# A change to a kernel

A Trainium2 kernel in Tile. Each change is traced through the code before it is run; then its result is given, and at the end why.

## The inputs

From the reference program:

~~~python
D_MODEL = 1024
BATCH = 1
SEQ = 1024
DEPTH = 2
N_A_LAYERS = DEPTH // 2
N_B_LAYERS = DEPTH - N_A_LAYERS
SSM_WIDTH = D_MODEL
GROUP = 16
N_GROUPS = SSM_WIDTH // GROUP
STATE = 64
DT_MIN = 1e-3
DT_MAX = 1e-1
N_HEADS = 16
HEAD_DIM = D_MODEL // N_HEADS
ATTN_WIDTH = N_HEADS * HEAD_DIM
Q_BLOCK = 128
EPS = 1e-6
GRID_W = 64
CTX_LEN = 256
NORM_EPS = 1e-6
ROPE_BASE = 10000.0
NEG_INF = -1e30
A_HEADS = 8
A_KV_HEADS = 2
A_HEAD_DIM = 64
WINDOW = 128
A_BLOCK = 128
B_WIDTH = 512
B_GROUPS = 4
B_CHUNK = 128
C_HEADS = 8
C_Q_LORA = 384
C_KV_LORA = 256
C_NOPE = 64
C_ROPE = 32
C_V = 64
C_BLOCK = 128
D_WIDTH = 512
D_CONV = 3
N_EXPERTS = 16
EXPERT_FF = 1024
EC_FACTOR = 2
A_Q_W = A_HEADS * A_HEAD_DIM
A_KV_W = A_KV_HEADS * A_HEAD_DIM
EVEN_CTX_COLS = 2 * A_KV_W
EVEN_IN = EVEN_CTX_COLS + A_Q_W + 2 * B_WIDTH
EVEN_OUT = A_Q_W + B_WIDTH
ODD_CTX_COLS = C_KV_LORA + C_ROPE
ODD_IN = ODD_CTX_COLS + C_Q_LORA + 3 * D_WIDTH
ODD_OUT = C_HEADS * C_V + D_WIDTH
N_ODD = DEPTH // 2
def setup_inputs(seed=0):
    out = dict(first_inputs(seed))
    for name, value in second_inputs(seed + 1).items():
        if name != "x":
            out[name + "_2"] = value
    return out
def setup_inputs(seed=0):
    import zlib
    import numpy as np
    out = dict(_drawn_inputs(seed))
    spreads = {}
    factors = {'a_norm_g': 8.0,
     'a_mod_b': 6.313,
     'a_A_re': 8.0,
     'a_b_glu': 8.0,
     'kv_norm_g': 8.0,
     'kv_mod_b': 8.0,
     'k_norm_g': 8.0,
     'b_norm_g': 8.0,
     'b_mod_b': 5.692,
     'q_norm_g': 8.0,
     'ctx_2': 3.312,
     'mod_b_2': 3.663,
     'norm2_g_2': 3.68,
     'ev_sink_2': 64.0,
     'ev_sgu_norm_g_2': 22.418,
     'ev_sgu_b_2': 11.843,
     'od_q_norm_g_2': 8.0,
     'od_w_uq_2': 3.658,
     'od_kv_norm_g_2': 8.0,
     'od_conv_w_2': 3.23}
    for name, (base, spread) in spreads.items():
        noise = np.random.default_rng([zlib.crc32(name.encode()), seed]).standard_normal(out[name].shape)
        drawn = base * np.exp(spread * noise) if base else spread * noise
        out[name] = jnp.asarray(drawn.astype(out[name].dtype))
    for name, factor in factors.items():
        out[name] = (out[name] * factor).astype(out[name].dtype)
    return out
~~~

## The kernel

This version passes the check below. Parts that the changes do not touch are left out, as marked.

~~~python
import math
from contextlib import ExitStack
import numpy as np
import concourse.bass as bass
import concourse.tile as tile
from concourse import mybir
F32 = mybir.dt.float32
F32R = mybir.dt.float32r
BF16 = mybir.dt.bfloat16
I32 = mybir.dt.int32
U32 = mybir.dt.uint32
AF = mybir.ActivationFunctionType
OP = mybir.AluOpType
AX = mybir.AxisListType
PSUM = bass.MemoryType.PSUM
DRAM = bass.MemoryType.DRAM
P = 128
D = 1024
KT = D // P
SEQ = 1024
NT = SEQ // P
CTX = 256
NCT = CTX // P
EPS = 1e-6
NEG = -1e30
GROUPS = 64
PAIRS = 32
STEP = 8
CHUNKS = SEQ // STEP
HEADS = 16
HD = 64
NEXP = 16
# ... lines 33 to 39 stand in the diff
    i = np.arange(P)
    cst[:, CI_ID:CI_ID + P] = np.eye(P, dtype=f)
    cst[:, CI_REV:CI_REV + P] = np.eye(P, dtype=f)[:, ::-1]
    caus = np.where(i[None, :] <= i[:, None], f(0), f(NEG))
    prev = np.where(i[None, :] >= i[:, None], f(0), f(NEG))
# ... lines 45 to 50 stand in the diff
        n = rot // 4
        inv = f(10000.0) ** (-np.arange(n, dtype=f) / f(n))
        ang = np.concatenate([row[:, None] * inv, col[:, None] * inv], -1).astype(f)
        c, s = np.cos(ang).astype(f), np.sin(ang).astype(f)
        return np.stack([np.concatenate([c, c], -1), np.concatenate([-s, s], -1)], 0)
    return {"k_cst": cst, "k_caus": caus, "k_prev": prev,
            "k_rope64": rope(64), "k_rope32": rope(32)}
class Act:
    def __init__(self, pool, n, nk=KT, name="a", bufs=2):
        self.pool, self.n, self.nk, self.name, self.bufs = pool, n, nk, name, bufs
        self.hi, self.lo = {}, {}
    def group(self, g):
        if g not in self.hi:
            w = min(512, self.n - g * 512)
            bufs = self.bufs if w == 512 else 1
            for part, tag in ((self.hi, "h"), (self.lo, "l")):
                part[g] = self.pool.tile([P, self.nk, w], F32R, name=f"{self.name}{tag}{w}", bufs=bufs)
        return self.hi[g], self.lo[g]
    def span(self, k, m, cnt):
        hi, lo = self.group(m // 4)
        c = slice(m % 4 * P, (m % 4 + cnt) * P)
        return hi[:, k, c], lo[:, k, c]
class ActK:
    def __init__(self, pool, n):
# ... lines 75 to 81 left out
class Sink:
    def __init__(self, pool, bufs, then):
        self.pool, self.bufs, self.then = pool, bufs, then
    def pair(self):
        return self.pool.tile([P, 2, D], F32, name="xin", bufs=self.bufs)
class Net:
    def __init__(self, ctx, tc, a, out):
        self.ctx, self.tc, self.nc, self.a, self.out = ctx, tc, tc.nc, a, out
        self.cp = self.pool("cst", 1)
        self.sm = self.pool("sm", 2)
# ... lines 92 to 119 left out
    def pool(self, name, bufs, space=None, ctx=None, side=None):
# ... lines 121 to 126 left out
    def load_consts(self):
        nc, cp = self.nc, self.cp
        self.cst = cp.tile([P, CI_END], F32, name="cst")
        nc.sync.dma_start(self.cst, self.a["k_cst"])
        self.id = self.cst[:, CI_ID:CI_ID + P]
        self.rev = self.cst[:, CI_REV:CI_REV + P]
        self.pick = self.cst[:, CI_PICK:CI_PICK + 1]
        self.idb = cp.tile([P, P], BF16, name="idb")
        self.nc.vector.tensor_copy(self.idb, self.id)
# ... lines 136 to 151 left out
    def columns(self, specs, name):
        nc = self.nc
        rows = sum(s[1].shape[0] for s in specs)
        src = self.col_source()
        at, r = {}, 0
        for key, ap in specs:
            k, w = ap.shape
# ... lines 159 to 161 left out
        ps = self.psC.tile([P, 512], F32, name="pC")
        nc.tensor.transpose(ps[:, :rows], src[:rows, :], self.id[:rows, :rows])
# ... lines 164 to 166 left out
    def rstd(self, ssq, n, width, name="rstd", bufs=2):
        nc = self.nc
        v = self.sm.tile([P, 16], F32, name="rs_v")
        nc.vector.tensor_scalar(v[:, :n], ssq, 1.0 / width, EPS, op0=OP.mult, op1=OP.add)
        r = self.sm.tile([P, 16], F32, name=name, bufs=bufs)
        nc.gpsimd.tensor_tensor(r[:, :n], v[:, :n], self.mhalf[:, :n], OP.pow)
        return r[:, :n]
    def load_w(self, W, c0, n):
        return [t for k in range(0, W.shape[0] // P, 2) for t in self.load_w2(W, k, c0, n)]
    def load_w2(self, W, k, c0, n):
        nc = self.nc
        kk = min(2, W.shape[0] // P - k)
# ... lines 179 to 182 left out
        nc.scalar.activation(hi[:, :kk, :n], raw[:, :kk, :n], AF.Copy)
# ... lines 184 to 187 left out
        mm(ps, lhsT=lh, rhs=rh, start=first, stop=False)
        mm(ps, lhsT=lh, rhs=rl, start=False, stop=False)
        return mm(ps, lhsT=ll, rhs=rh, start=False, stop=last)
# ... lines 191 to 215 left out
    def split(self, hi, lo, src):
        self.nc.scalar.activation(hi, src, AF.Copy)
        self.nc.vector.tensor_tensor(lo, src, hi.bitcast(F32), OP.subtract)
    def rms(self, tiles):
        n = len(tiles)
        ssq = self.sm.tile([P, 4], F32, name="ssq")
        for j in range(n):
            junk = self.sm.tile([P, D], BF16, name="junk", bufs=1)
            self.nc.scalar.activation(junk, tiles[j], AF.Square, accum_out=ssq[:, j:j + 1])
        return self.rstd(ssq[:, :n], n, D)
    def norm_steps(self, pool, pair, gs, sh, hT, m0):
        nc = self.nc
        rows = []
        def scale():
            t = pair() if callable(pair) else pair
# ... lines 231 to 234 left out
        def turn(k):
            ps = self.psT.tile([P, 512], F32, name="pT").rearrange("p (i c) -> p i c", i=2)
            h = pool.tile([P, 2, 2 * P], F32, name="htmp", bufs=2)
            for i in range(2):
                for j in range(2):
                    nc.tensor.transpose(ps[:, i, j * P:(j + 1) * P], rows[j][:, (k + i) * P:(k + i + 1) * P], self.id)
            nc.vector.tensor_scalar(h[:, 0], ps[:, 0], gs[:, k:k + 1], sh[:, k:k + 1], op0=OP.mult, op1=OP.add)
            nc.scalar.activation(h[:, 1], ps[:, 1], AF.Identity, scale=gs[:, k + 1:k + 2], bias=sh[:, k + 1:k + 2])
            hi, lo = hT.span(slice(k, k + 2), m0, 2)
            self.split(hi, lo, h)
        return [scale] + [lambda k=k: turn(k) for k in range(0, hT.nk, 2)]
    def load_pair(self, sink, src, t0):
        t = sink.pair()
        self.nc.sync.dma_start(t, src.rearrange("(t p) d -> p t d", p=P)[:, t0:t0 + 2])
        return t
    def to_T(self, pool, rows, kr, hT, m0, k, gs=None, sh=None):
# ... lines 251 to 253 left out
        ps = self.psT.tile([P, 512], F32, name="pT")
        for j in range(cnt):
            nc.tensor.transpose(ps[:, j * P:(j + 1) * P], rows[j][:, kr * P:(kr + 1) * P], self.id)
        src = ps[:, :w]
# ... lines 258 to 266 left out
    def mod_steps(self, W, vecs, part, use):
# ... lines 268 to 273 left out
        def step(q):
            rest()
            c0 = part * D + q * P
            acc = self.mp.tile([P, 2, P], F32, name="macc", bufs=3)
            for h in range(2):
                raw = self.mp.tile([P, 4, P], F32, name="mraw", bufs=2)
                nc.sync.dma_start(raw, W[h * 512:(h + 1) * 512, c0:c0 + P].rearrange("(k p) c -> p k c", p=P))
                for i, v in enumerate(vecs):
                    t = self.mp.tile([P, 4, P], F32, name="mprod")
                    G(t, raw, v[:, 4 * h:4 * h + 4, None].to_broadcast([P, 4, P]), OP.mult)
# ... lines 284 to 295 left out
    def mod_entry(self, out, q, blocks, sel, bias, gain):
        nc = self.nc
        nv, n = len(blocks), len(blocks[0])
        ps = self.mod_psum()[:, :nv * n].rearrange("p (v n) -> p v n", v=nv)
# ... lines 300 to 302 left out
        wide = lambda t: t[:, None, q:q + n].to_broadcast([P, nv, n])
# ... lines 304 to 310 left out
    def mod_row(self, nv, bias, name, gain=None):
        nc = self.nc
        d = self.dram.tile([1, nv, D], F32, name=name)
        n = nv * KT
        box = {}
        def use(q, blocks, sel):
# ... lines 317 to 320 left out
            if q + len(blocks[0]) == KT:
                ps = self.mod_psum()
                nc.tensor.transpose(ps[:n, :P], t[:, :nv].rearrange("p v k -> p (v k)"), self.id)
# ... lines 324 to 327 left out
    def start_a(self, pool, space, rows, W, hT):
# ... lines 329 to 331 left out
        gate_d, gate = self.mod_row(1, c["bA"][:, 16:24], "gateA")
        self.gateA = gate_d[:, 0]
        mod = a["a_mod_w"][0].rearrange("(k p) (v d) -> p k v d", p=P, d=D)
        v32 = pool.tile([P, KT, 32], F32, name="v32")
        nc.vector.tensor_copy(v32, self.sc[:, :, None].to_broadcast([P, KT, 32]))
# ... lines 337 to 344 left out
        rn = self.rstd(ssq, NT, D)
        def scale(k):
            nc.vector.tensor_tensor(rows[k], rows[k], rn[:, :, None].to_broadcast([P, NT, P]), OP.mult)
        acc = [self.psA.tile([P, 2, 512], F32, name="pA") for _ in range(2)]
        w, box = [], {}
        def fetch(k):
# ... lines 351 to 354 left out
            def load(t, i, n):
                for v in range(2):
                    self.started = nc.sync.dma_start(t[:, :, v], mod[:, i:i + n, v, k * P:(k + 1) * P]).ins
            if k < KT - 1:
                load(half, 0, KT)
            else:
                load(half[:, :4], 0, 4)
                with self.tc.issue_after(self.started):
# ... lines 363 to 372 left out
            nc.scalar.activation(box[k], ps[:, :2 * P], AF.Copy)
        def columns(k):
            ps = self.psT.tile([P, 512], F32, name="pT")
            for v in range(2):
                nc.tensor.matmul(ps[:, v:v + 1], lhsT=box[k][:, v * P:(v + 1) * P], rhs=self.pick, start=True, stop=True)
# ... lines 378 to 382 left out
        for k in range(KT):
# ... lines 384 to 386 left out
            for g in range(2):
                ps = self.psT.tile([P, 512], F32, name="pT")
                for j in range(4):
                    nc.tensor.transpose(ps[:, j * P:(j + 1) * P], rows[k][:, 4 * g + j], self.id)
# ... lines 391 to 404 left out
        self.later("gateA", self.mod_steps(a["a_mod_w"][0], [self.sc], 2, gate))
        u = space[:, :2048].rearrange("p (g j c) -> p g j c", g=16, c=16)
        for m in range(0, NT, 2):
            nc.scalar.activation(u[:, :, m:m + 2], acc[m // 4][:, m % 4 // 2].rearrange("p (j g c) -> p g j c", j=2, c=16), AF.Copy)
        return w, u
    def mods_b(self):
# ... lines 411 to 419 left out
        gate_d, gate = self.mod_row(1, c["bB"][:, 16:24], "gateB")
        self.gateB = gate_d[:, 0]
        for key, part, use in (("B", 1, gs), ("B", 0, sh), ("gateB", 2, gate)):
# ... lines 423 to 441 left out
    def bcast_row(self, pool, d, name, bufs=1):
# ... lines 443 to 445 left out
    def load_rows(self, pool, src, t0, n, name="xin", bufs=4):
# ... lines 447 to 453 left out
    def cmul(self, pool, outr, outi, xr, xi, yr, yi, shape, shared=False):
# ... lines 455 to 472 left out
        src = tp.tile([PAIRS, 3, P], F32, name="s5src")
# ... lines 474 to 487 left out
        ps = self.psC.tile([P, 512], F32, name="pC")
# ... lines 489 to 543 left out
    def s5_in_tables(self, tp, ep, pin, bb):
        nc = self.nc
        def step(q):
            ex = ep.tile([P, 2, 4, STEP, 16], F32, name="ex", bufs=2)
            shp = [P, 4, STEP, 16]
# ... lines 549 to 561 left out
    def s5_out_tables(self, tp, pw, bb):
# ... lines 563 to 584 left out
        def step(q):
            cc, dv, bz = box["cc"], box["dv"], box["bz"][q // 4 % 2]
            ca = tp.tile([P, 2, 4, STEP + 1, 16], F32, name="ca", bufs=1)
            shp = [P, 4, STEP + 1, 16]
# ... lines 589 to 611 left out
    def layer_a(self, x_d, follow):
# ... lines 613 to 653 left out
        for half in range(2):
            if half:
                w = self.load_w(a["a_w_in"][0], 512, 512)
            for nb in (2 * half, 2 * half + 1):
# ... lines 658 to 674 left out
                if nb % 2 == 0:
                    S = state()
# ... lines 677 to 734 left out
    def resid_out(self, xT, W, segs, sink):
        nc = self.nc
        with ExitStack() as ctx:
            rp = self.pool("res", 1, ctx=ctx)
# ... lines 739 to 786 left out
    def s5_scan(self, pool, S, w):
# ... lines 788 to 790 left out
        def step(dst, src, m):
            for eng, q, tag in ((self.nc.vector, slice(0, cut), "v"), (self.nc.gpsimd, slice(cut, S.shape[2]), "g")):
                d, s = dst[:, :, q], src[:, :, q]
                shp = list(d.shape)
# ... lines 795 to 811 left out
    def s5_out(self, op, cb, U_d, S, y_d):
        nc = self.nc
        def load(name, src, shape, bufs=1):
# ... lines 815 to 820 left out
        st = S[:, :, cb % 4 * 4:cb % 4 * 4 + 4, 0:CHUNKS]
        if cb < 4:
            st = load("s_in", st, [P, 2, 4, CHUNKS])
# ... lines 824 to 839 left out
        for hf in range(2):
            sl = slice(hf * 512, (hf + 1) * 512)
# ... lines 842 to 847 left out
    def softmax_rows(self, pool, parts, p, rsum, scale=1.0, sink=None):
        nc = self.nc
        n = len(parts)
        st = pool.tile([P, 4], F32, name="st", bufs=8)
# ... lines 852 to 866 left out
    def pv_steps(self, pool, ps_, kts, v, done):
# ... lines 868 to 871 left out
        def av(kt):
# ... lines 873 to 875 left out
            with ExitStack() as order:
                for s in range(2):
                    mm = nc.tensor.matmul(box["acc"][s * 64:(s + 1) * 64, c], lhsT=v(kt, s), rhs=pt[s][:, c],
                                          start=(kt == 0), stop=(kt == last))
                    if s == 0:
                        self.tc.add_manual_dep(mm.ins, copies[1].ins.name, mybir.DependencyInfo(
# ... lines 882 to 932 left out
        ps = self.psT.tile([P, 512], F32, name="pT")
# ... lines 934 to 953 left out
    def layer_b(self, x_d, o_d, hp, hctx, follow):
# ... lines 955 to 960 left out
        fp = self.pool("fB", 1, ctx=fctx)
# ... lines 962 to 996 left out
        def plain(W, nb, hT, dst, hook=None):
# ... lines 998 to 1050 left out
    def forget(self, pool, hT, F_d):
# ... lines 1052 to 1059 left out
        for j in range(2):
            ps = self.psC.tile([P, 512], F32, name="pC")
            sl = slice(j * 512, (j + 1) * 512)
# ... lines 1063 to 1074 left out
        nc.scalar.activation(hi, e, AF.Copy, scale=-1.0)
# ... lines 1076 to 1078 left out
    def fox_units(self, kp, pools, q_d, k_d, v_d, zb_d, F_d, oT):
        nc = self.nc
        vals, keys, qs = {}, {}, {}
# ... lines 1082 to 1085 left out
        def prep(hp_, b):
# ... lines 1087 to 1092 left out
            def kstep():
                if b == 0:
                    vals[hp_] = kp.tile([P, NT, P], F32, name="vp", bufs=2)
# ... lines 1096 to 1127 left out
        def near(hp_, t, pl, rs):
            nk = (t + 1) * P
            S = self.psA.tile([P, 2, 512], F32, name="pA")
# ... lines 1131 to 1133 left out
            st = pools[0].tile([P, 4], F32, name="st", bufs=8)
# ... lines 1135 to 1139 left out
        def far(hp_, s, t, pl, rs):
            nk = (t + 1) * P
            S = self.psA.tile([P, 2, 512], F32, name="pA").rearrange("p a b -> p (a b)")
# ... lines 1143 to 1190 left out
    def window_units(self, ap_, q_d, cat_d, kh, kl, v, sk):
# ... lines 1192 to 1207 left out
        def scores(t, h, pl, st):
# ... lines 1209 to 1213 left out
            S = self.psA.tile([P, 2, 512], F32, name="pA").rearrange("p a b -> p (a b)")
# ... lines 1215 to 1243 left out
        for t in range(TT):
            pl, box = ([], []), {}
            def start(box=box):
                box["st"] = ap_.tile([P, 3, 8], F32, name="stE", bufs=4)
            def sums(box=box):
                st = box["st"]
# ... lines 1250 to 1265 left out
    def even_layer(self, m, x_d, c_d, xo_d, co_d, hp, hctx, follow):
# ... lines 1267 to 1296 left out
        def evq(m, cnt, ps):
            for j in range(cnt):
# ... lines 1299 to 1303 left out
                else:
                    nc.scalar.activation(qt, src, AF.Copy)
# ... lines 1306 to 1315 left out
        nc.sync.dma_start(sg, a["ev_sgu_norm_g_2"][0:1].to_broadcast([P, 512]))
# ... lines 1317 to 1320 left out
        for g in range(4):
            nc.tensor.transpose(pt[:, g * P:(g + 1) * P], ws[:, g], self.id)
        nc.scalar.activation(wsT.rearrange("p g q -> p (g q)"), pt, AF.Copy)
        def evv(m, cnt, ps):
            for j in range(cnt):
# ... lines 1326 to 1329 left out
                st = self.sm.tile([P, 4], F32, name="lnst", bufs=4)
                nc.scalar.activation(vt, ps[:, j], AF.Gelu_apprx_tanh, accum_out=st[:, 0:1])
                nc.vector.tensor_scalar(st[:, 0:1], st[:, 0:1], 1.0 / 512, None, op0=OP.mult)
                nc.vector.tensor_scalar(vt, vt, st[:, 0:1], None, op0=OP.subtract)
                sq = self.sm.tile([P, D], BF16, name="junk", bufs=1)
                nc.scalar.activation(sq[:, :512], vt, AF.Square, accum_out=st[:, 1:2])
                r = self.rstd(st[:, 1:2], 1, 512, name="lnr", bufs=4)
# ... lines 1337 to 1340 left out
                for g in range(4):
                    c = slice(g * P, (g + 1) * P)
# ... lines 1343 to 1348 left out
        def evkv(m, cnt, ps):
            m = last[m]
            for j in range(cnt):
# ... lines 1352 to 1358 left out
                nc.scalar.activation(v[:, t], ps[:, j, 128:256].rearrange("p (h d) -> p h d", d=HD), AF.Copy)
            done = m + cnt
            if done % 4 == 0 or done == TT:
                t0 = (done - 1) // 4 * 4
                w = (done - t0) * P
                for g in range(2):
                    pt = self.psT.tile([P, 512], F32, name="pT")
                    for t in range(t0, done):
                        nc.tensor.transpose(pt[:, (t - t0) * P:(t - t0 + 1) * P],
                                            kst[:, t % 4, g].rearrange("p u d -> p (u d)"), self.id)
# ... lines 1369 to 1374 left out
        def turn_cat(t0, cnt):
            rows = []
            def load():
                for j in range(cnt):
                    r = (self.whi, self.wlo)[j % 2].tile([P, D], F32, name=("whi", "wlo")[j % 2])
# ... lines 1380 to 1382 left out
        with ExitStack() as ctx:
            ap_ = self.pool("aE", 1, ctx=ctx)
            sk = ap_.tile([P, 2, 8], F32, name="sink")
            nc.sync.dma_start(sk[:, 0], a["ev_sink_2"][0:1].to_broadcast([P, 8]))
# ... lines 1387 to 1405 left out
    def mla_units(self, kp, pools, q_d, k_d, v_d, o_d):
# ... lines 1407 to 1410 left out
        src, keys, qs = {}, {}, {}
# ... lines 1412 to 1417 left out
        def turn(hp_, s, nm, dst, t0, cnt):
            ps = self.psT.tile([P, 512], F32, name="pT")
            for j in range(cnt):
                nc.tensor.transpose(ps[:HW, j * P:(j + 1) * P], src[hp_][nm][:, t0 + j, s], self.id)
            self.split(dst[0], dst[1], ps[:HW, :cnt * P])
# ... lines 1423 to 1443 left out
        def scores(hp_, s, t, pl, rs):
            b, j = divmod(t, 4)
            q, k = qs[hp_, s, b], keys[hp_, s]
            S = self.psA.tile([P, 2, 512], F32, name="pA").rearrange("p a b -> p (a b)")
            S2 = self.psT.tile([P, 512], F32, name="pT")
            c = slice(j * P, (j + 1) * P)
# ... lines 1450 to 1455 left out
        def weigh(rs, box):
            box["r"] = pools[0].tile([P, 512], F32, name="oto", bufs=2)
            nc.scalar.activation(box["r"], self.down(rs, 4), AF.Copy)
# ... lines 1459 to 1482 left out
    def odd_layer(self, m, x_d, c_d, xo_d, follow):
# ... lines 1484 to 1503 left out
        with ExitStack() as c2:
# ... lines 1505 to 1507 left out
            def evc(b, ps):
                nc.scalar.activation(u[:, b], ps.rearrange("p a b -> p (a b)"), AF.Copy)
# ... lines 1510 to 1524 left out
        rp = self.pool("rO", 1, ctx=rctx, side="right")
        kvp = self.pool("kvO", 1, ctx=kvctx, side="right")
        kvT, qT = Act(kvp, NTOK, 2, "kv"), Act(rp, SEQ, 3, "q")
        kr = kvp.tile([P, TT, RO], F32, name="kr")
        rt = rp.tile([P, 2, NT, RO], F32, name="ropeO")
        for i in range(2):
            nc.sync.dma_start(rt[:, i], a["k_rope32"][i].rearrange("(t p) d -> p t d", p=P))
        with ExitStack() as c2:
            ep = self.pool("eO", 1, ctx=c2)
            def low_rank(width, dst, gcol, tag):
                nk = width // P
                def fn(m0, cnt, ps):
                    sq = ep.tile([P, width], F32, name="lsq", bufs=1)
                    ss = self.sm.tile([P, 4], F32, name="lss")
# ... lines 1539 to 1542 left out
                    for j in range(cnt):
                        t = ep.tile([P, width], F32, name="lrow", bufs=3)
                        nc.scalar.activation(t, ps[:, j, 0:width], AF.Copy, scale=r[:, j:j + 1])
                        rows.append(t)
                    for k in range(nk):
                        pt = self.psT.tile([P, 512], F32, name="pT")
                        for j in range(cnt):
                            nc.tensor.transpose(pt[:, j * P:(j + 1) * P], rows[j][:, k * P:(k + 1) * P], self.id)
                        h = ep.tile([P, 2 * P], F32, name="lh", bufs=2)
                        nc.vector.tensor_scalar(h[:, :cnt * P], pt[:, :cnt * P], gcol[:, k:k + 1], None, op0=OP.mult)
                        hi, lo = dst.span(k, m0, cnt)
# ... lines 1554 to 1568 left out
        with kvctx:
            ep = self.pool("uO", 1, ctx=kvctx, side="right")
            for nb in range(2):
                def evk(m0, cnt, ps, nb=nb):
                    for j in range(cnt):
# ... lines 1574 to 1576 left out
                        nc.scalar.activation(kt[:, :, 0:NO], kv[:, :, 0:NO], AF.Copy)
                        nc.vector.tensor_copy(kt[:, :, NO:], kr[:, t, None, :].to_broadcast([P, 4, RO]))
                        nc.sync.dma_start(k_d[t, :, nb * 4:(nb + 1) * 4], kt)
                        vt = ep.tile([P, 4, NO], F32, name="vt", bufs=3)
                        nc.scalar.activation(vt, kv[:, :, NO:], AF.Copy)
# ... lines 1582 to 1585 left out
        with ExitStack() as c2:
            ep = self.pool("vO", 1, ctx=c2, side="right")
            self.rate = (0, 0)
            for nb in range(2):
# ... lines 1590 to 1592 left out
                def evq(m0, cnt, ps, nb=nb):
                    for j in range(cnt):
# ... lines 1595 to 1597 left out
                        nc.scalar.activation(qt[:, :, 0:NO], q4[:, :, 0:NO], AF.Copy)
# ... lines 1599 to 1620 left out
    def router(self, rp, wr, mv):
        nc = self.nc
        src = self.sm.tile([P, P], F32, name="colsrc", bufs=1)
        for i, key in enumerate(("gs2", "sh2")):
            nc.sync.dma_start(src[i * KT:(i + 1) * KT], mv[key][0].rearrange("(k p) -> k p", p=P))
        ps = self.psC.tile([P, 512], F32, name="pC")
        nc.tensor.transpose(ps[:, :2 * KT], src[:2 * KT], self.id[:2 * KT, :2 * KT])
        cols = rp.tile([P, 2, KT], F32, name="rcols", bufs=2)
        nc.vector.tensor_copy(cols.rearrange("p a b -> p (a b)"), ps[:, :2 * KT])
        w = [rp.tile([P, KT, NEXP], F32, name=f"rw{i}", bufs=2) for i in range(2)]
        for i in range(2):
            nc.vector.tensor_tensor(w[i], wr, cols[:, i, :, None].to_broadcast([P, KT, NEXP]), OP.mult)
        ones = rp.tile([P, P], F32, name="rones")
        nc.gpsimd.memset(ones, 1.0)
        ps = self.psC.tile([P, 512], F32, name="pC")
        for k in range(KT):
            nc.tensor.matmul(ps[:, :NEXP], lhsT=ones, rhs=w[1][:, k], start=(k == 0), stop=(k == KT - 1))
        add = rp.tile([P, NEXP], F32, name="radd", bufs=2)
        nc.vector.tensor_copy(add, ps[:, :NEXP])
        return w[0], add
    def route_steps(self, rp, pair, t0, router, affine, af, h_d, put, spare):
        nc = self.nc
        hold = {}
        rows = [pair[:, j] for j in range(2)]
        def start():
            hold["r"] = self.rms(rows)
        def logits(k):
            if k == 0:
                hold["pl"] = self.psC.tile([P, 512], F32, name="pC")
            pt = self.psT.tile([P, 512], F32, name="pT")
            for i in range(2):
                for j in range(2):
                    nc.tensor.transpose(pt[:, (2 * i + j) * P:(2 * i + j + 1) * P],
                                        rows[j][:, (k + i) * P:(k + i + 1) * P], self.id)
            ht = rp.tile([P, 512], F32, name="h2t", bufs=2)
            if k % 4:
                nc.vector.tensor_copy(ht, pt)
            else:
                nc.scalar.activation(ht, pt, AF.Copy)
            for i in range(2):
                for j in range(2):
                    nc.tensor.matmul(hold["pl"][:, j * NEXP:(j + 1) * NEXP], lhsT=ht[:, (2 * i + j) * P:(2 * i + j + 1) * P],
                                     rhs=router[0][:, k + i], start=(k + i + j == 0), stop=(k + i + j == KT))
        def soft():
            A = af[:, t0:t0 + 2]
            st = self.sm.tile([P, 2, 2], F32, name="rmx")
            for j in range(2):
                nc.vector.scalar_tensor_tensor(A[:, j], hold["pl"][:, j * NEXP:(j + 1) * NEXP], hold["r"][:, j:j + 1],
                                               router[1], op0=OP.mult, op1=OP.add)
            nc.vector.tensor_reduce(st[:, 0], A, AX.X, OP.max, negate=True)
# ... lines 1671 to 1681 stand in the diff
            wide = lambda v: v[:, None, :].to_broadcast([P, 2, D])
            if spare:
                for j, t in enumerate(rows):
                    for v, op in ((r[:, j:j + 1].to_broadcast([P, D]), OP.mult), (gs, OP.mult), (sh, OP.add)):
                        nc.gpsimd.tensor_tensor(t, t, v, op)
            else:
                for j, t in enumerate(rows):
                    nc.vector.scalar_tensor_tensor(t, t, r[:, j:j + 1], gs, op0=OP.mult, op1=OP.mult)
                nc.vector.tensor_tensor(pair, pair, wide(sh), OP.add)
            nc.sync.dma_start(h_d.rearrange("(t p) d -> p t d", p=P)[:, t0:t0 + 2], pair)
        return [start] + [lambda k=k: logits(k) for k in range(0, KT, 2)] + [soft, norm]
    def top(self, fp, rp, work, rows, cap, tag):
        nc = self.nc
        vals = fp.tile([rows, cap], F32, name="tv" + tag)
        idx = fp.tile([rows, cap], U32, name="ti" + tag)
        work = [work, rp.tile([P, 512], F32, name="h2t", bufs=2)[:work.shape[0], :work.shape[1]]]
        n = cap // 8
        c = [slice(r * 8, r * 8 + 8) for r in range(n)]
        for r in range(n + 1):
            if r < n:
                nc.vector.max(vals[:, c[r]], work[r % 2])
            if r:
                nc.vector.max_index(idx[:, c[r - 1]], vals[:, c[r - 1]], work[(r - 1) % 2])
            if r + 1 < n:
# ... lines 1706 to 1711 stand in the diff
        halves = w.shape[0] == NEXP
        n = 2 * cap if halves else cap
        gate = fp.tile([n, NEXP], F32, name="gt" + tag)
        idx = fp.tile([n, NEXP], I32, name="ix" + tag)
        if halves:
            v, fi = self.top(fp, rp, w, NEXP, cap, tag)
            both = fp.tile([NEXP, 2, 2, cap], F32, name="bh" + tag)
            nc.vector.tensor_copy(both[:, 0], v[:, None, :].to_broadcast([NEXP, 2, cap]))
            for i in range(2):
                nc.vector.tensor_scalar(both[:, 1, i], fi, 2.0, float(i), op0=OP.mult, op1=OP.add)
            ps = self.psT.tile([P, 512], F32, name="pT")
            for i in range(2):
                nc.tensor.transpose(ps[:n, i * NEXP:(i + 1) * NEXP], both[:, i].rearrange("e h c -> e (h c)"),
                                    self.id[:NEXP, :NEXP])
# ... lines 1726 to 1741 stand in the diff
        nc.vector.tensor_tensor(mk, s[:, 0, 0:16], rv[:, 0], OP.is_ge)
        nc.vector.tensor_tensor(gate, s[:, 0, 0:16], rv[:, 0], OP.max)
# ... lines 1744 to 1750 stand in the diff
        key = lambda k: f"{layer}{k}"
        with ExitStack() as ctx:
            fp = self.pool("ff", 1, ctx=ctx, side="right")
            rctx = ExitStack()
            rp = self.pool("rt", 1, ctx=rctx, side="right")
            wr = fp.tile([P, KT, NEXP], F32, name="wr")
# ... lines 1757 to 1764 stand in the diff
                wc = fp.tile([NEXP, CTX], F32, name="wkc")
            self.require(key("gs2"), key("sh2"))
            rows = {}
            def affine(v):
                if v not in rows:
                    rows[v] = [self.bcast_row(rp, m[v][k], k + "b") for k in ("gs2", "sh2")]
                return rows[v]
            routers = [self.router(rp, wr, mv) for mv in m[:1 if c_d is None else 2]]
# ... lines 1773 to 1787 stand in the diff
            ep = self.pool("fe", 1, ctx=ctx)
            ring = [(raw_pool, "fraw", nraw)] * nraw + [(self.wraw, "wraw", 3)] * 3
            turn, tiles = [0], []
            extra = {} if c_d is not None else dict(zip((7, 14, 15, 27), ("g", "gt0", "gt1", "y")))
            self.require(key("gate2"))
            m5 = self.bcast_row(ep, m[0]["gate2"], "m5")
            if c_d is not None:
                m5c = ep.tile([2 * CCAP, 512], F32, name="m5c")
                for i in range(2):
                    nc.sync.dma_start(m5c[i * CCAP:(i + 1) * CCAP],
                                      m[1]["gate2"][0:1, i * 512:(i + 1) * 512].to_broadcast([CCAP, 512]))
                half_rows = lambda d: d.rearrange("t (h c) -> (t h) c", h=2)
            def wtile(W, k):
                i = len(tiles)
                tiles.append(k)
                if i in extra:
                    raw = ep.tile([P, D], F32, name=extra[i], bufs=2 if extra[i] == "y" else 1)
                else:
                    pool, name, bufs = ring[turn[0] % len(ring)]
                    turn[0] += 1
                    raw = pool.tile([P, D], F32, name=name, bufs=bufs)
                nc.sync.dma_start(raw, W[k * P:(k + 1) * P])
                hi = self.whi.tile([P, D], F32R, name="whi")
                lo = self.wlo.tile([P, D], F32R, name="wlo")
                if len(early) < layer:
                    early.append(k)
                    nc.scalar.activation(hi, raw, AF.Copy)
                    nc.gpsimd.tensor_tensor(lo, raw, hi.bitcast(F32), OP.subtract)
                elif out is not None and len(tiles) > 46 * KT and k in (0, 2, 5):
                    nc.scalar.activation(hi, raw, AF.Copy)
                    nc.gpsimd.tensor_tensor(lo, raw, hi.bitcast(F32), OP.subtract)
                elif len(early) < 4 + layer:
                    early.append(k)
                    nc.scalar.activation(hi, raw, AF.Copy, scale=one)
# ... lines 1822 to 1827 left out
            nc.vector.tensor_scalar(one, idx[:, 0:1], 0, None, op0=OP.is_ge)
            def matT(rows, xt):
                for b in range(2):
                    ps = self.psT.tile([P, 512], F32, name="pT")
                    for j in range(4):
                        k = 4 * b + j
                        nc.tensor.transpose(ps[:, j * P:(j + 1) * P], rows[:, k * P:(k + 1) * P], self.id)
                    sl = slice(4 * b, 4 * b + 4)
                    self.split(xt[0][:, sl].rearrange("p k s -> p (k s)"), xt[1][:, sl].rearrange("p k s -> p (k s)"), ps)
            def matTc(rows, xc):
                ps = self.psT.tile([P, 512], F32, name="pT")
                n = 2 * CCAP
                for k in range(4):
                    nc.tensor.transpose(ps[:, k * n:(k + 1) * n], rows[:, k * P:(k + 1) * P], self.id[:n, :n])
                nc.scalar.activation(xc.rearrange("p (h k) s -> p k h s", h=2),
                                     ps[:, :4 * n].rearrange("p (k h s) -> p k h s", k=4, h=2), AF.Copy)
            chain = []
            def product(W, xt, xc, hook=None):
                with ExitStack() as order:
                    if chain:
                        order.enter_context(self.tc.issue_after(chain[-1]))
# ... lines 1849 to 1851 left out
                    for k in range(KT):
# ... lines 1853 to 1856 left out
                        for n in range(2):
                            c = slice(n * 512, (n + 1) * 512)
                            last = self.mm3(ps[:, n], xt[0][:, k], xt[1][:, k], hi[:, c], lo[:, c], k == 0, k == KT - 1)
                cs = None
                if xc is not None:
                    with self.tc.issue_after(last.ins):
# ... lines 1863 to 1867 left out
                    chain.append(last.ins)
                    cs = ep.tile([2 * CCAP, 512], F32, name="cs", bufs=2)
                    nc.scalar.activation(cs, pc[64:128], AF.Copy)
# ... lines 1871 to 1873 left out
            def fetch(e):
                xs = ep.tile([P, D], F32, name="xs", bufs=1)
                nc.gpsimd.indirect_dma_start(out=xs, out_offset=None, in_=h_d,
                                             in_offset=bass.IndirectOffsetOnAxis(ap=idx[:, e:e + 1], axis=0))
# ... lines 1878 to 1880 left out
                if c_d is not None:
                    xsc = ep.tile([2 * CCAP, 512], F32, name="xsc", bufs=1)
                    nc.gpsimd.indirect_dma_start(out=xsc, out_offset=None, in_=half_rows(hc_d),
                                                 in_offset=bass.IndirectOffsetOnAxis(ap=idxc[:, e:e + 1], axis=0))
                    xcs[e] = ep.tile([P, KT, CCAP], F32, name="xc", bufs=2)
                    matTc(xsc, xcs[e])
            def first(e):
                pa, ca = product(a["exp_w1_2"][layer, e], xts[e], xcs[e])
                gs[e] = ep.tile([P, D], F32, name="g", bufs=1)
                nc.scalar.activation(gs[e], pa, AF.Silu)
                if ca is not None:
                    cgs[e] = ep.tile([2 * CCAP, 512], F32, name="cg", bufs=1)
                    nc.scalar.activation(cgs[e], ca, AF.Silu)
            def second(e):
# ... lines 1895 to 1899 left out
                if cb is not None:
                    nc.vector.tensor_tensor(cgs[e], cb, cgs[e], OP.mult)
                    gcs[e] = ep.tile([P, KT, CCAP], F32, name="gc", bufs=1)
                    matTc(cgs[e], gcs[e])
            def third(e):
                hook = None
                if out is not None and e == NEXP - 1:
# ... lines 1907 to 1909 left out
                y = ep.tile([P, D], F32, name="y", bufs=2)
                nc.vector.scalar_tensor_tensor(y, py, gate[:, e:e + 1], m5, op0=OP.mult, op1=OP.mult)
                if out is not None and e == NEXP - 1:
                    nc.vector.tensor_tensor(lastx[0], lastx[0], y, OP.add)
                    final_norm(lastx[0])
                    nc.gpsimd.indirect_dma_start(out=out, out_offset=bass.IndirectOffsetOnAxis(ap=idx[:, e:e + 1], axis=0),
                                                 in_=lastx[0], in_offset=None)
                    return
                nc.gpsimd.indirect_dma_start(out=x_d, out_offset=bass.IndirectOffsetOnAxis(ap=idx[:, e:e + 1], axis=0),
                                             in_=y, in_offset=None, compute_op=OP.add)
                if cy is not None:
                    nc.vector.scalar_tensor_tensor(cy, cy, gatec[:, e:e + 1], m5c, op0=OP.mult, op1=OP.mult)
                    nc.gpsimd.indirect_dma_start(out=half_rows(c_d), out_offset=bass.IndirectOffsetOnAxis(ap=idxc[:, e:e + 1], axis=0),
# ... lines 1923 to 1925 left out
            def final_norm(t):
                ssq = self.sm.tile([P, 4], F32, name="ssq")
                junk = self.sm.tile([P, D], BF16, name="junk", bufs=1)
                nc.scalar.activation(junk, t, AF.Square, accum_out=ssq[:, 0:1])
                r = self.rstd(ssq[:, 0:1], 1, D)
                nc.vector.scalar_tensor_tensor(t, t, r, fgs[0], op0=OP.mult, op1=OP.mult)
            def final_load():
                lastx.append(ep.tile([P, D], F32, name="xs", bufs=1))
                nc.gpsimd.indirect_dma_start(out=lastx[0], out_offset=None, in_=x_d,
                                             in_offset=bass.IndirectOffsetOnAxis(ap=idx[:, NEXP - 1:NEXP], axis=0))
                fgs.append(raw_pool.tile([P, D], F32, name="fraw", bufs=nraw))
                nc.sync.dma_start(fgs[0], a["final_g_2"].rearrange("(o d) -> o d", o=1)[0:1].to_broadcast([P, D]))
            def final_row(t):
                r = raw_pool.tile([P, D], F32, name="fraw", bufs=nraw)
# ... lines 1940 to 1945 left out
            for e in range(NEXP):
                if e + 1 < NEXP:
                    fetch(e + 1)
                second(e)
                if e + 1 < NEXP:
# ... lines 1951 to 1979 left out
    def forward(self):
        scr = lambda n, name: self.dram.tile([n, D], F32, name=name)
# ... lines 1982 to 2001 left out
def kernel(**inputs):
# ... lines 2003 to 2007 left out
    aps = {n: nc.dram_tensor(n, v.shape, mybir.dt.from_np(v.dtype), kind="ExternalInput").ap() for n, v in arrays.items()}
    out = nc.dram_tensor("out", (1, SEQ, D), F32, kind="ExternalOutput").ap()
# ... lines 2010 to 2014 left out
~~~

## The check

Each version is built for the chip and then run in the instruction-level simulator with its race detector on. The run must end, and the outputs must be finite and agree with the reference within bounds. A version can fail by a data race, a semaphore race, a deadlock, NaN or inf, wrong values, a read of memory that it has not written, or a refusal by the build. The simulator fills memory that was never written with NaN and refuses most reads of bytes that still belong to an earlier tile. Tile gives a tile its slot at its first write; tiles of one tag take their slots in the order in which the code first writes them, while other ready work may be reordered; a deadlock over slots is found when the kernel is built.

## Change 1, to the kernel above

~~~diff
--- before.py
+++ after.py
@@ -33,7 +33,7 @@
 CAP = 128
 CCAP = 32
 FF = 1024
-CI_ID, CI_REV, CI_PICK, CI_SAME, CI_END = 0, 128, 256, 258, 274
+CI_ID, CI_REV, CI_PICK, CI_SAME, CI_AHEAD, CI_END = 0, 128, 256, 258, 274, 280
 def shape_constants():
     f = np.float32
     cst = np.zeros((P, CI_END), f)
@@ -45,6 +45,10 @@
     cst[::32, CI_PICK] = 1.0
     cst[16::32, CI_PICK + 1] = 1.0
     cst[i, CI_SAME + i % 16] = 1.0
+    for r in range(3):
+        on = (i % 64 // 16 > r).astype(f)
+        cst[:, CI_AHEAD + r] = on
+        cst[:, CI_AHEAD + 3 + r] = 5.0 * (on - 1.0)
     def rope(rot):
         row = np.repeat(np.arange(SEQ // 64, dtype=f), 64)
         col = np.tile(np.arange(64, dtype=f), SEQ // 64)
@@ -1671,11 +1675,15 @@
             for j in range(2):
                 nc.scalar.activation(A[:, j], A[:, j], AF.Exp, bias=st[:, 0, j:j + 1], accum_out=st[:, 1, j:j + 1])
             nc.vector.reciprocal(st[:, 1], st[:, 1])
-            nc.vector.tensor_tensor(A, A, st[:, 1, :, None].to_broadcast([P, 2, NEXP]), OP.mult)
+            n = put.shape[0]
+            shp = [P, 2, n // NEXP, NEXP]
+            many = rp.tile([P, 2, n], F32, name=f"many{n}", bufs=2)
+            nc.vector.tensor_tensor(many.rearrange("p j (c e) -> p j c e", e=NEXP), A[:, :, None, :].to_broadcast(shp),
+                                    st[:, 1, :, None, None].to_broadcast(shp), OP.mult)
             ps = self.psT.tile([P, 512], F32, name="pT")
             for j in range(2):
-                nc.tensor.transpose(ps[:NEXP, j * P:(j + 1) * P], A[:, j], self.id)
-            nc.scalar.activation(put, ps[:NEXP, :2 * P], AF.Copy)
+                nc.tensor.transpose(ps[:n, j * P:(j + 1) * P], many[:, j], self.id)
+            nc.scalar.activation(put, ps[:n, :2 * P], AF.Copy)
         def norm():
             gs, sh = affine()
             r = hold["r"]
@@ -1706,6 +1714,27 @@
                 nc.vector.match_replace(work[(r + 1) % 2], vals[:, c[r]], work[r % 2], -1.0)
         fi = fp.tile([rows, cap], F32, name="tf" + tag)
         nc.vector.tensor_copy(fi, idx)
+        return vals, fi
+    def top_ahead(self, fp, rp, work, tag):
+        nc = self.nc
+        vals = fp.tile([P, 32], F32, name="tv" + tag)
+        idx = fp.tile([P, 32], U32, name="ti" + tag)
+        work = [work, self.sm.tile([P, D], BF16, name="junk", bufs=1).bitcast(F32)]
+        ahead = self.cst[:, CI_AHEAD:CI_AHEAD + 6]
+        for r in range(-3, 13):
+            src, dst = work[(r + 3) % 2], work[r % 2]
+            c = slice(2 * r, 2 * r + 8)
+            v = vals[:, c] if r >= 0 and r % 4 == 0 else rp.tile([P, 8], F32, name="m8" + tag, bufs=2)
+            nc.vector.max(v, src)
+            if r < 0:
+                nc.vector.tensor_scalar(v, v, ahead[:, r + 3:r + 4], ahead[:, r + 6:r + 7], op0=OP.mult, op1=OP.add)
+            if r < 12:
+                nc.vector.match_replace(dst, v, src, -1.0)
+            if r >= 0 and r % 4 == 0:
+                nc.vector.max_index(idx[:, c], v, src)
+        fi = fp.tile([P, 32], F32, name="tf" + tag)
+        nc.vector.tensor_copy(fi, idx)
+        nc.vector.tensor_scalar(fi[64:128], fi[64:128], 512.0, None, op0=OP.add)
         return vals, fi
     def choose(self, fp, rp, w, cap, tag):
         nc = self.nc
@@ -1726,16 +1755,18 @@
             nc.vector.tensor_copy(gate, ps[:n, 0:NEXP])
             nc.vector.tensor_copy(idx, ps[:n, NEXP:2 * NEXP])
             return gate, idx
-        v, fi = self.top(fp, rp, w, 48, cap, tag)
-        nc.vector.tensor_scalar(fi[32:48], fi[32:48], 512.0, None, op0=OP.add)
+        pair = self.top_ahead(fp, rp, w, tag)
         ps = self.psT.tile([P, 512], F32, name="pT")
-        nc.tensor.transpose(ps[:, 0:48], v, self.id[:48, :48])
-        nc.tensor.transpose(ps[:, 48:96], fi, self.id[:48, :48])
-        s = fp.tile([P, 2, 48], F32, name="sl" + tag)
-        nc.vector.tensor_copy(s.rearrange("p a b -> p (a b)"), ps[:, :96])
+        pick = self.id.rearrange("p (h c e) -> p c h e", h=2, c=4)
+        for c in range(4):
+            for i in range(2):
+                nc.tensor.matmul(ps[32 * c:32 * c + 32, 32 * i:32 * i + 32].rearrange("p (h e) -> p h e", h=2),
+                                 lhsT=pair[i], rhs=pick[:, c], start=(i == 0), stop=(i == 1))
+        s = fp.tile([P, 2, 32], F32, name="sl" + tag)
+        nc.vector.tensor_copy(s.rearrange("p a b -> p (a b)"), ps[:, :64])
         pr = self.psT.tile([P, 512], F32, name="pT")
         for i in range(2):
-            nc.tensor.matmul(pr[:, i * NEXP:(i + 1) * NEXP], lhsT=self.rev, rhs=s[:, i, 32:48], start=True, stop=True)
+            nc.tensor.matmul(pr[:, i * NEXP:(i + 1) * NEXP], lhsT=self.rev, rhs=s[:, i, 16:32], start=True, stop=True)
         rv = fp.tile([P, 2, NEXP], F32, name="rv" + tag)
         nc.vector.tensor_copy(rv.rearrange("p a b -> p (a b)"), pr[:, :2 * NEXP])
         mk = fp.tile([P, NEXP], F32, name="mk" + tag)
@@ -1744,7 +1775,7 @@
         df = fp.tile([P, NEXP], F32, name="df" + tag)
         nc.vector.tensor_tensor(df, s[:, 1, 0:16], rv[:, 1], OP.subtract)
         nc.vector.tensor_tensor(df, df, mk, OP.mult)
-        nc.vector.tensor_tensor(idx, df, rv[:, 1], OP.add)
+        self.chosen = nc.vector.tensor_tensor(idx, df, rv[:, 1], OP.add).ins
         return gate, idx
     def ffn(self, layer, m, x_d, c_d, out=None):
         nc, a = self.nc, self.a
@@ -1757,8 +1788,7 @@
             nc.sync.dma_start(wr, a["router_w_2"][layer].rearrange("(k p) e -> p k e", p=P))
             h_d = self.dram.tile([SEQ, D], F32, name=f"h2_d{layer}")
             af = fp.tile([P, NT, NEXP], F32, name="af")
-            w = fp.tile([48, 512], F32, name="wk")
-            nc.vector.memset(w, 0.0)
+            w = fp.tile([P, 512], F32, name="wk")
             if c_d is not None:
                 hc_d = self.dram.tile([CTX, D], F32, name="h2c_d")
                 afc = fp.tile([P, NCT, NEXP], F32, name="afc")
@@ -1773,15 +1803,17 @@
             def then(t, pair):
                 if t < NT:
                     g, c = t // 4, t % 4 * P
-                    args = (t, routers[0], lambda: affine(0), af, h_d, w[32 * g:32 * g + 16, c:c + 2 * P], t >= 4)
+                    args = (t, routers[0], lambda: affine(0), af, h_d, w[64 * g:64 * g + 64, c:c + 2 * P], t >= 4)
                 else:
                     args = (0, routers[1], lambda: affine(1), afc, hc_d, wc, True)
                 self.front += self.route_steps(rp, pair, *args)
             yield Sink(rp, 3, then)
             self.flush()
-            gate, idx = self.choose(fp, rp, w, CAP, "l")
+            with self.tc.high_priority():
+                gate, idx = self.choose(fp, rp, w, CAP, "l")
             if c_d is not None:
-                gatec, idxc = self.choose(fp, rp, wc, CCAP, "c")
+                with self.tc.issue_after(self.chosen):
+                    gatec, idxc = self.choose(fp, rp, wc, CCAP, "c")
             rctx.close()
             nraw = 18 if c_d is not None else 21
             raw_pool = self.pool("fraw", nraw, ctx=ctx)
~~~

### Trace

1. The hunks in order.
- Constants: `CI_AHEAD` = 274, `CI_END` = 280. `k_cst` gains three columns `on` and three columns `5.0 * (on - 1.0)`.
- `soft`: the product no longer goes back into `A`. It goes to a new rp tile `many16` or `many64` (bufs 2), and the transposes write `ps[:n]`.
- `top` still ends in `return vals, fi`, and a new `top_ahead` follows it. It makes tags `tvl`, `til`, `tfl` [128, 32], adds `m8l` of [P, 8] bufs 2, and takes the sm tile `junk` viewed as F32.
- `choose`: eight matmuls replace two transposes, and `sl` becomes [P, 2, 32].
- `self.chosen` is recorded at the `idx` write.
- `ffn`: `wk` becomes [P, 512], its memset goes, and `put` becomes 64 rows. `high_priority` and `issue_after` wrap the two `choose` calls.

2. Constants. `i % 64 // 16 > r` groups as ((i % 64) // 16) > r. With copy number c = (p % 64) // 16, c = 0 gives on = 0,0,0, c = 1 gives 1,0,0, c = 2 gives 1,1,0 and c = 3 gives 1,1,1. The off column is 0 where on is 1 and -5 elsewhere. `nc.sync.dma_start(self.cst, self.a["k_cst"])` loads all 280 columns, so the new six are written before use. The old offsets are unchanged.

3. `soft`, main rows. n = 64, shp = [128, 2, 4, 16]. `A[:, :, None, :]` repeats 16 experts over four copies, and `st[:, 1, :, None, None]` is [128, 2, 1, 1]. Are three free dimensions legal on VectorE? The Trainium skill (DVE scalar operands) describes the tensor_tensor layout as three 3-D patterns; beyond the partition step these operands need three, as a shape like [P, 4, STEP, 16] also would. Both inputs and the output start at partition 0. The transpose of `many[:, j]`, [128, 64], gives `ps[:64, j*128:(j+1)*128]`. Both j halves are written before ScalarE reads 256 columns. For the context n = 16 and the copy dimension has size 1, so the old result appears.

4. Does anyone still need the normalised `A`? The printed readers of the probabilities are `w` and `wc`, both filled from `put`. `af` appears only as an argument to `route_steps` in printed lines; what omitted lines do with it cannot be seen.

5. Is `wk` fully written without the memset? t = 0: rows 0:64, columns 0:256. t = 2: rows 0:64, columns 256:512. t = 4: rows 64:128, columns 0:256. t = 6: rows 64:128, columns 256:512. All 128 × 512 are covered. Starts 0 and 64 with 64 partitions are quadrant-aligned. Row 64g + 16c + e holds expert e, half g, copy c.

6. `top_ahead` ping-pong. r = -3: src = work[0], dst = work[(-3) % 2 = 1]. r = -2: src = work[1], dst = work[0]. r = 0: src = work[3 % 2 = 1], dst = work[0]. r = 11: src = work[0], dst = work[1]. r = 12: src = work[1], no replace. Source and destination always differ, and each src is the previous dst. `max_index(idx[:, c], v, src)` runs after the replace, but the replace wrote dst only, so src still holds the values.

7. Ranks. r = -3 reads `ahead[:, 0:1]` and `ahead[:, 3:4]`; r = -1 reads columns 2 and 5. An active row keeps v and removes its top eight. An inactive row gets v*0 - 5 = -5. Could -5 match something? Probabilities are positive and removed entries are -1.0, so no entry matches and dst becomes a copy of src. Copy c therefore enters r = 0 with 8c entries removed. r = 0, 4, 8, 12 store at columns 0:8, 8:16, 16:24, 24:32, which is slice(2r, 2r+8). With k = r/4 the stored block is ranks 8c + 32k to +7. The last, c = 3 and k = 3, is ranks 120 to 127. All 32 columns of `vals` and `idx` are written. The negative slice at r < 0 is computed but never used.

8. `junk`. 1024 BF16 elements are 2048 bytes, hence 512 F32, matching `w`. The first write is the r = -3 replace, over the whole width, before r = -2 reads it. Could the single slot make a cycle? Earlier `junk` tiles belong to `rms` calls already issued by `self.flush()`; each is finished by its own Square, and none waits on `choose`. No cycle. Whether `bitcast` accepts a change of element size on a tile is not shown by a printed use; only F32R to F32 is seen. This stays an open risk.

9. `m8l` with bufs 2: every writer and reader is VectorE, in code order, with waits from the framework. A v stored in `vals` has its own columns. No overlap.

10. Matmuls. `pick[:, c]` is [128, 2, 16] with columns 64h + 16c + e. `lhsT=pair[i]` is [128, 32]. Output row m, column (h, e) is pair[i][64h+16c+e, m], landing at partition 32c + m, column 32i + 16h + e. Shapes [32, 2, 16] agree. Output starts are 0, 32, 64 and 96, the column-tile starts the Trainium skill (TensorE) requires. Row tile is full K = 128 each time, so different row tiles in one bank do not arise.

11. Flags. i = 0 has start, i = 1 has none. The Trainium skill (PSUM) says the start clears the bits over the bank in the written quadrant, and a later matmul overwrites where the bit is clear. For c = 1, i = 0 clears quadrant 1 and sets columns 0:32; i = 1 at columns 32:64 finds clear bits and overwrites. Each c has its own quadrant, and the groups run one after another. `ps[:, :64]` is written on all 128 partitions before the copy into `sl`.

12. The order is now permuted: partition p = 32c + 8k + j holds rank 32k + 8c + j. Does the merge with `self.rev` still pair rank q with rank 127 - q? 127 - p has digits 3-c, 3-k, 7-j, so its rank is 32(3-k) + 8(3-c) + (7-j) = 127 - (32k+8c+j). It does. `s[:, i, 16:32]` is h = 1, the second half, whose indices gained 512 through `fi[64:128]`. Gate and idx share the permutation, and the expert loop scatters by idx, so slot order is immaterial. One-hot sums of finite values and indices at most 1023 stay exact.

13. Scheduling wrappers. `self.chosen` is set in the main `choose`, which runs before the context one opens `issue_after`. The context VectorE instructions queue behind it, and the main branch reads nothing from `wc`. No reverse edge, so no cycle. `pT` tiles keep code order. Whether `high_priority` exists is not shown in printed lines; its name suggests priority only, with dependencies intact.

14. Space. fp shrinks by 3 × 384 + 128 = 1280 bytes. rp grows by 1024 + 256 + 64 = 1344, and the constants by 24 before padding, by none after it. Growth is near 64 bytes per partition in layer 0; the total cannot be formed.

15. Weighing. The riskiest new access is the eight partial-quadrant matmuls feeding a permuted merge. It closes on `start=(i == 0)` per quadrant and on the reversal keeping rank 127 - q. The element-size-changing `bitcast` and an SBUF total near the limit remain as unproved ways to be refused by the build. The forecast is that the version passes.

Verdict before the run: it passes the check (chance of passing: 84 in 100).

### Result

The version passed the check. It also gave the right result on a Trainium2 chip.

## Why change 1 passed

A near version read memory that it had not written, or went out of bounds:

~~~text
RuntimeError: Attempt to read data for sbuf tensor junk_18975 (id: 2948) accessed memory that's potentially conflicting with
  - junk_13761 (line 227, 
~~~

From that version to this one:

~~~diff
--- before.py
+++ after.py
@@ -1723,5 +1723,5 @@
         ahead = self.cst[:, CI_AHEAD:CI_AHEAD + 6]
         for r in range(-3, 13):
-            src, dst = work[r % 2], work[(r + 1) % 2]
+            src, dst = work[(r + 3) % 2], work[r % 2]
             c = slice(2 * r, 2 * r + 8)
             v = vals[:, c] if r >= 0 and r % 4 == 0 else rp.tile([P, 8], F32, name="m8" + tag, bufs=2)
~~~

The place where this could most easily break is the first trip of the ping-pong in `top_ahead`. `work[0]` is the written probability tile; `work[1]` is a new `junk` tile from `self.sm`, which nothing has written yet.

The loop starts at r = -3. In Python (-3) % 2 = 1, and (-3 + 3) % 2 = 0. So `src, dst = work[(r + 3) % 2], work[r % 2]` makes `nc.vector.max` read `work[0]`, and `match_replace` writes all 512 F32 columns of `junk`. At r = -2 the source is `junk`, now fully written, and each later source is the destination of the trip before. At r = 12 the source is `work[1]`, written at r = 11.

The near version had `work[r % 2]` as source, so r = -3 read `junk` first. Its message fits: the read of `junk_18975` met bytes still belonging to `junk_13761`, an earlier tile of the one-slot tag. The message names both tiles; that the reader is the first `nc.vector.max` is likely, since the two versions differ only in this line.

The deciding rule comes from the check and the message: for most reads, the bytes of a tile that are read must be written before they are read, and a reused slot still holds the earlier tile's bytes until then.

The trace in hindsight. The forecast was right. Step 6 decided it, with step 8: src is `work[0]` and dst `work[1]` at r = -3, and the replace fills `junk` over its whole width before r = -2 reads it. Two statements on the side are false. Step 8 says that the earlier `junk` tiles belong to `rms` calls, but `evv` in `even_layer` also takes a `junk` tile from `self.sm`; its own Square finishes that one too, so no cycle follows. Step 15 calls the matmuls partial-quadrant, but each writes the 32 partitions from 32c, which is one whole quadrant. Recounted: the 8c entries removed per copy, ranks up to 120 to 127, the reversal to 127 - q, and the net 64 bytes in layer 0 all agree with the code. Step 8's `bitcast` from BF16 to F32, step 13's `high_priority` and step 14's space were open; the build and run settle them. Step 8's claim that `self.flush()` had already issued the earlier users rested on left-out code, as did step 4 on readers of `af`. Step 15 named the matmuls as riskiest rather than the ping-pong parity.

To carry over. When a two-buffer loop starts at a negative or odd index and one buffer is fresh scratch, evaluate both modulo indices on the first trip and confirm that the source is the written buffer and that the scratch is written in full before it is first read.
